# A change to a kernel

A Trainium2 kernel in Tile. Each change is traced through the code before it is run; then its result is given, and at the end why.

## The inputs

From the reference program:

~~~python
D_MODEL = 2048
BATCH = 1
SEQ = 256
DEPTH = 1
DEC_BATCH = 8
DEC_SEQ = 4
PAST_LEN = 2048
PAGE_SIZE = 128
MIX_WIDTH = D_MODEL
ATTN_WIDTH = MIX_WIDTH // 2
HG_WIDTH = MIX_WIDTH - ATTN_WIDTH
QK_DIM = 64
V_DIM = 2 * QK_DIM
ATTN_HEADS = ATTN_WIDTH // V_DIM
ATTN_KV_HEADS = ATTN_HEADS // 2
ATTN_GROUP = ATTN_HEADS // ATTN_KV_HEADS
HG_EXPAND = 128
HG_V_DIM = 128
HG_HEADS = HG_WIDTH // HG_V_DIM
HG_F_DIM = HG_HEADS * HG_EXPAND
Q_COLS = ATTN_HEADS * 2 * QK_DIM
K_COLS = ATTN_KV_HEADS * 2 * QK_DIM
V_COLS = ATTN_KV_HEADS * V_DIM
IN_COLS = Q_COLS + K_COLS + V_COLS + 2 * HG_F_DIM + 2 * HG_WIDTH
Q_BLOCK = 128
HG_CHUNK = 64
N_GROUPS = 4
EXPERTS_PER_GROUP = 4
N_EXPERTS = N_GROUPS * EXPERTS_PER_GROUP
TOP_K_INNER = 2
D_FF_EXPERT = D_MODEL // 4
NORM_EPS = 1e-6
ALIBI_MAX_BIAS = 8.0
kernel_name = "hymba_diffattn_hgrn2_hmoe_step"
~~~

The reference program's inputs, by name, type and shape:

~~~text
x_prompt: float32 [1, 256, 2048]
x_sample: float32 [8, 4, 2048]
cache_k: float32 [1, 160, 128, 4, 128]
cache_v: float32 [1, 160, 128, 4, 128]
state_hgrn: float32 [1, 8, 8, 128, 128]
page_table: int32 [8, 16]
c_prompt: float32 [1, 2048]
c_sample: float32 [8, 2048]
norm1_g: float32 [1, 2048]
norm2_g: float32 [1, 2048]
w_ada: float32 [1, 2048, 12288]
b_ada: float32 [1, 12288]
w_in: float32 [1, 2048, 6144]
q_norm_g: float32 [1, 64]
k_norm_g: float32 [1, 64]
lambda_q1: float32 [1, 64]
lambda_k1: float32 [1, 64]
lambda_q2: float32 [1, 64]
lambda_k2: float32 [1, 64]
subln_g: float32 [1, 128]
hg_lower_bound: float32 [2, 1024]
hg_norm_g: float32 [1, 128]
w_out: float32 [1, 2048, 2048]
w_router_group: float32 [1, 2048, 4]
b_router_group: float32 [1, 4]
w_router_expert: float32 [1, 4, 2048, 4]
b_router_expert: float32 [1, 4, 4]
w_exp_gate: float32 [1, 16, 2048, 512]
w_exp_up: float32 [1, 16, 2048, 512]
w_exp_down: float32 [1, 16, 512, 2048]
~~~

## The kernel

This version passes the check below. Parts that the changes do not touch are left out, as marked.

~~~python
from contextlib import ExitStack, contextmanager
from itertools import islice
import numpy as np
import concourse.bass as bass
import concourse.tile as tile
import concourse.bacc as bacc
from concourse import mybir
from concourse.bass import ds
F32 = mybir.dt.float32
F32R = mybir.dt.float32r
I32 = mybir.dt.int32
U8 = mybir.dt.uint8
AF = mybir.ActivationFunctionType
OP = mybir.AluOpType
AX = mybir.AxisListType
PSUM = bass.MemoryType.PSUM
D = 2048
KC = 16
NP_TOK = 256
NS_TOK = 32
NT = NP_TOK + NS_TOK
# ... lines 22 to 28 left out
LEVELS = (64, 32, 16, 8, 4, 2, 1)
# ... lines 30 to 55 left out
M3 = 8
# ... lines 57 to 60 left out
def _tables():
# ... lines 62 to 96 left out
    def level(h, q):
        same = (p[:, None] // (2 * h)) == (q // (2 * h))
        return same & (p[:, None] % (2 * h) < h) & (q % (2 * h) >= h)
    every, own = p[None, :], p[:, None] // 32 * 32 + np.arange(32)[None, :]
    ms = [level(64, every), level(32, every), level(2, every), level(1, every), np.eye(128, dtype=bool)]
    ms += [level(h, own) for h in LEVELS[2:]] + [p[:, None] == own]
    return cols, cst, np.ascontiguousarray(np.concatenate(ms, 1).astype(np.float32))
COLS, CST, CMASK = _tables()
def weave(*streams):
    live = [[g, n, 0] for g, n in streams if n]
    while live:
        s = min(live, key=lambda x: x[2] / x[1])
        try:
            next(s[0])
            s[2] += 1
        except StopIteration:
            live.remove(s)
class Step:
    def __init__(self, tc, io):
        self.tc, self.nc, self.io = tc, tc.nc, io
        self.flip = 0
# ... lines 118 to 123 stand in the diff
    def c(self, name, rows=128):
        a, b = COLS[name]
        return self.cst[0:rows, a:b]
    def mm(self, out, lhsT, rhs, start, stop):
        return self.queued(self.nc.tensor.matmul(out, lhsT=lhsT, rhs=rhs, start=start, stop=stop))
    def tr(self, out, in_):
        n = in_.shape[0]
        return self.queued(self.nc.tensor.transpose(out, in_, self.ident[0:n, 0:n]))
    def queued(self, m):
# ... lines 133 to 145 stand in the diff
        yield
        self.visiting = None
    def copy(self, out, in_):
        self.flip ^= 1
        if self.flip:
            self.nc.scalar.copy(out, in_)
        else:
            self.nc.vector.tensor_copy(out, in_)
    def slab(self, kind, shape):
        if kind == "exp" and self.once:
            ring, tag = self.once.pop()
# ... lines 157 to 162 left out
    def load(self, kind, dst, src):
        getattr(self.nc, QUEUE[kind]).dma_start(dst, src)
# ... lines 165 to 176 left out
    def misc(self, name):
        return self.bank("misc", name)
# ... lines 179 to 184 left out
    def start(self, const, small):
        nc, io = self.nc, self.io
        self.first = small
# ... lines 188 to 193 left out
        self.cmask = const.tile([128, CMASK.shape[1]], U8, name="cmask")
# ... lines 195 to 211 left out
        nc, io, small = self.nc, self.io, self.first
# ... lines 213 to 243 left out
        nc, io, small = self.nc, self.io, self.first
# ... lines 245 to 267 left out
        nc, io = self.nc, self.io
# ... lines 269 to 289 left out
        self.hT = self.mix.tile([128, KC, NT], F32, tag="mixT", name="hT")
# ... lines 291 to 316 left out
        row = self.mod.tile([128, 256], F32, name="row01", tag="row")
# ... lines 318 to 343 left out
    def ada(self, g):
        nc = self.nc
        row = self.mod.tile([128, 512], F32, name=f"mrow{g}", tag="row3" if g == 3 else "row")
        self.mrow[g] = row
        pm = self.bank("pm", "pm")
        for k in range(KC):
# ... lines 350 to 354 left out
            def products(h):
                for j in range(4):
                    self.mm(pm[32 * j:32 * j + 32, 256 * h:256 * h + 256], self.cT[:, k, :],
                            ws[h][:, 256 * j:256 * j + 256], k == 0 and h == 1, False)
# ... lines 359 to 368 left out
        if g < 5:
# ... lines 370 to 374 left out
            src = p.rearrange("p (h c j r) -> p h c j r", h=2, c=2, j=4)[:, :, :, :, 0:9]
# ... lines 376 to 383 left out
    def modulated(self):
        self.mt[0], self.mt[1] = (self.first.tile([128, KC, 9], F32, name=f"mt{g}") for g in range(2))
        hi, lo = (self.parts.tile([128, KC, NT], F32R, name=n) for n in ("hhi", "hlo"))
        hs = self.soon.tile([128, KC, NS_TOK], F32, name="hs")
        return hi, lo, hs
    def modulate(self, q, src):
# ... lines 390 to 392 left out
        hi, lo, hs = src
        ks = slice(q * 4, q * 4 + 4)
        for kc in range(q * 4, q * 4 + 4):
# ... lines 396 to 398 left out
            else:
                nc.vector.tensor_scalar(v, v, a[:, kc, 0:1], b[:, kc, 0:1], op0=OP.mult, op1=OP.add)
        v = h[:, ks, 256:288].rearrange("p k (b t) -> p k b t", t=4)
        w = hs[:, ks, :].rearrange("p k (b t) -> p k b t", t=4)
        bc = lambda m: m[:, ks, 1:9][:, :, :, None].to_broadcast([128, 4, 8, 4])
# ... lines 404 to 406 left out
        self.split(h[:, ks, :], hi[:, ks, :], lo[:, ks, :])
    def split(self, x, hi, lo):
        with self.tc.high_priority(offset=PRIO):
            self.nc.scalar.copy(hi, x)
            self.nc.vector.tensor_sub(lo, x, hi.bitcast(F32))
# ... lines 412 to 418 stand in the diff
        self.split(w.rearrange("p a b -> p (a b)"), hi, lo)
        return hi, lo
    def by_tokens(self, wname, blk, src, done):
        hi, lo, hs = src
        ps = {}
        def make(s):
# ... lines 425 to 429 left out
            def prep():
# ... lines 431 to 433 left out
                for k in range(2):
                    kc = s * 2 + k
                    for j in range(4):
                        self.mm(ps[2][32 * j:32 * j + 32, 0:128], hs[:, kc, :], w[:, k, j * 128:(j + 1) * 128],
# ... lines 438 to 455 left out
    def by_features(self, wname, blk, src, done):
        hi, lo = src[0:2]
# ... lines 458 to 462 left out
        def make(hs, s, ps):
# ... lines 464 to 471 left out
            def main():
                if s == 0:
                    ps.extend([self.acc("pf0"), self.acc("pf1")])
                for j in range(2):
                    for k in range(4):
                        kc = s * 4 + k
                        c0 = k * 256 + j * 128
                        self.mm3(ps[j][:, 0:NT], [x[:, c0:c0 + 128] for x in box["p"]],
                                 [hi[:, kc, :], lo[:, kc, :]], kc == 0, kc == KC - 1)
                    if s == 3:
                        after(done, hs * 2 + j, ps[j][:, 0:NT])
            return fetch, prep, main
        return [make(hs, s, ps) for hs, ps in ((0, []), (1, [])) for s in range(4)]
    def run(self, jobs, stops=()):
        nf = np_ = 0
        for i, (_, _, main) in enumerate(jobs):
            lim = min([x for x in stops if x > i] + [len(jobs)])
            while nf < min(i + 1 + AHEAD_JOBS, len(jobs)):
                jobs[nf][0]()
                nf += 1
            while np_ < min(i + 1 + AHEAD_PREP, lim):
# ... lines 493 to 498 stand in the diff
    def head_norm(self, x, n, out):
        nc = self.nc
        sq = self.wk.tile([128, 512], F32, tag="sq", name="sq")
# ... lines 502 to 504 left out
        nc.vector.tensor_reduce(ss[:, 0:n], sq[:, 0:n * 64].rearrange("p (g d) -> p g d", d=64), axis=AX.X, op=OP.add)
# ... lines 506 to 508 left out
    def got_k(self, p0, p1, p2):
        nc, io = self.nc, self.io
# ... lines 511 to 513 left out
        for i, p in enumerate((p0, p1)):
# ... lines 515 to 526 left out
        flat = kn[:, 0:2, :].rearrange("p g d -> p (g d)")
# ... lines 528 to 533 left out
        nc, io = self.nc, self.io
# ... lines 535 to 544 left out
    def got_q(self, blk):
        def done(j, p):
# ... lines 547 to 600 left out
    def prompt_attention(self, kv, qT, r, s):
        nc = self.nc
        dist = self.c("dist")
        for i in range(2):
            nk = 128 * (i + 1)
            L = self.wk.tile([128, 2, 2, 256], F32, tag="L", name="L", bufs=2)
# ... lines 607 to 638 left out
            po = self.misc("po")
# ... lines 640 to 644 left out
            on = self.wk.tile([128, 2, 128], F32, tag="on", name="on", bufs=1)
# ... lines 646 to 660 left out
    def got_f(self, half):
        def done(j, p):
# ... lines 663 to 668 left out
            nc.vector.tensor_scalar(self.hk[:, j, :], self.lf[:, j, :], self.noml[:, h:h + 1], self.oml[:, h:h + 1],
                                    op0=OP.mult, op1=OP.add)
            if j % 2:
                for q in (j - 1, j):
                    h = half * 4 + q
                    nc.scalar.activation(self.lf[:, q, :], self.lf[:, q, :], AF.Ln, bias=self.lb[:, h:h + 1],
                                         scale=self.oml[:, h:h + 1])
                for q in (j - 1, j):
                    for c in range(2):
                        v = self.lf[:, q, c * 128:(c + 1) * 128]
                        nc.vector.tensor_tensor_scan(v, self.ones, v, 0.0, op0=OP.mult, op1=OP.add)
# ... lines 680 to 682 left out
        return done
    def got_hq(self, half):
        def done(j, p):
            nc = self.nc
            if j == 0:
                self.hq = self.hga.tile([128, 4, NT], F32, name="hq", tag="hq")
# ... lines 689 to 697 stand in the diff
        v = lambda a: a.rearrange("p a (m z h) -> p a m z h", z=2, h=h)
        X, G_, K_, Q_ = v(x), v(G), v(k), v(q)
        hd, m = X.shape[1], X.shape[2]
        for a in range(hd):
            ref = G_[:, a, :, 0, h - 1:h].to_broadcast([128, m, h])
            nc.vector.tensor_sub(X[:, a, :, 0, :], ref, G_[:, a, :, 0, :])
            nc.vector.tensor_sub(X[:, a, :, 1, :], G_[:, a, :, 1, :], ref)
        nc.scalar.activation(x, x, AF.Exp)
        for a in range(hd):
            nc.vector.tensor_mul(X[:, a, :, 0, :], X[:, a, :, 0, :], K_[:, a, :, 0, :])
            nc.vector.tensor_mul(X[:, a, :, 1, :], X[:, a, :, 1, :], Q_[:, a, :, 1, :])
    def intra(self, half, pr):
        nc = self.nc
        if pr == 0:
            self.AT = [None, None, None]
            self.qG = self.hg.tile([128, 4, 160], F32, name="qG", tag="qG")
            self.kd = self.hg.tile([128, 2, 4, 128], F32, name="kd", tag="kd")
            self.eg = self.hg.tile([128, 4, 2], F32, name="eg", tag="eg")
        hs = slice(pr * 2, pr * 2 + 2)
        G, k, q = (a[:, hs, 0:256] for a in (self.lf, self.hk, self.hq))
        A = self.hg.tile([128, 2, 2, 128], F32, name="A", tag="A", bufs=2)
        nc.gpsimd.memset(A, 0.0)
        self.AT[pr] = A
# ... lines 721 to 732 stand in the diff
                    if h > 16:
                        cs = slice(c * 128, (c + 1) * 128)
                        self.mm(p[:, o * 128:(o + 1) * 128], l[:, a, cs], r[:, a, cs], True, True)
                        continue
                    for j in range(4):
                        cs = slice(c * 128 + j * 32, c * 128 + j * 32 + 32)
                        self.mm(p[32 * j:32 * j + 32, o * 32:(o + 1) * 32], l[:, a, cs], r[:, a, cs], True, True)
            if h > 16:
                nc.vector.copy_predicated(flat, self.cmask[:, i * 128:(i + 1) * 128][:, None, :].to_broadcast([128, 4, 128]),
                                          p.rearrange("p (a t) -> p a t", a=4))
# ... lines 743 to 748 stand in the diff
        e = self.hg.tile([128, 2, 256], F32, name="X", tag="X", bufs=2)
        for a in range(2):
            Gc = G[:, a, :].rearrange("p (c t) -> p c t", c=2)
            nc.vector.tensor_sub(e[:, a, :].rearrange("p (c t) -> p c t", c=2),
# ... lines 753 to 758 stand in the diff
                self.tr(p[:, (a * 2 + c) * 128:(a * 2 + c + 1) * 128], e[:, a, c * 128:(c + 1) * 128])
        self.copy(self.kd[:, :, hs, :].rearrange("p c a k -> p a c k"), p.rearrange("p (a c k) -> p a c k", a=2, c=2))
        nc.scalar.activation(self.qG[:, hs, 0:128], G[:, :, 128:256], AF.Exp)
        nc.vector.tensor_mul(self.qG[:, hs, 0:128], self.qG[:, hs, 0:128], q[:, :, 128:256])
        nc.scalar.activation(self.eg[:, hs, :], G[:, :, 127::128], AF.Exp)
    def intra_sample(self, half):
        nc = self.nc
        G, k, q = (a[:, :, 256:288] for a in (self.lf, self.hk, self.hq))
        A = self.hg.tile([128, 128], F32, name="As", tag="As")
        nc.gpsimd.memset(A, 0.0)
        self.As = A
        kk = self.hg.tile([128, 4, 32], F32, name="ks", tag="ks")
        qq = self.hg.tile([128, 4, 32], F32, name="qs", tag="qs")
# ... lines 772 to 786 stand in the diff
            nc.vector.tensor_sub(e[:, a, :].rearrange("p (b t) -> p b t", t=4),
# ... lines 788 to 793 stand in the diff
        self.copy(self.kds, p[:, 0:128])
        nc.scalar.activation(self.qG[:, :, 128:160], G, AF.Exp)
        nc.vector.tensor_mul(self.qG[:, :, 128:160], self.qG[:, :, 128:160], q)
        self.egs = self.hg.tile([128, 8, 4], F32, name="egs", tag="egs")
        nc.scalar.activation(self.egs.rearrange("p b h -> p h b"), Gb[:, :, :, 3], AF.Exp)
    def got_hi(self, half):
        def done(j, p):
            nc, io = self.nc, self.io
            if j == 0:
                self.hi = self.hg.tile([128, 1152], F32, name="hi", tag="hi")
                self.his = self.hg.tile([128, 4, 32], F32, name="his", tag="his")
            hi = self.hi
            if j % 2 == 0:
                self.hiT = self.hg.tile([128, 2, 256], F32, name="hiT", tag="X", bufs=2)
            self.copy(self.hiT[:, j % 2, :], p[:, 0:256])
# ... lines 809 to 849 stand in the diff
            ring, tag, bufs = ((self.hg, "st", STB), (self.cc, "kTc", KTB))[half and s < 2]
            st = ring.tile([128, 2, 4, 128], F32, tag=tag, name="st", bufs=bufs)
            for b in range(2):
                self.nc.sync.dma_start(st[:, b], self.io["state_hgrn"][0, s * 2 + b, half * 4:half * 4 + 4]
                                       .rearrange("h k v -> k h v"))
            self.states.append(st)
            yield
    def with_states(self, half, jobs):
        fetch, prep, main = jobs[0]
        def first():
            fetch()
# ... lines 861 to 903 stand in the diff
        w = n * 32
        g = self.mixT[:, 8 + half * 4:12 + half * 4, t0:t0 + w]
        self.nc.vector.scalar_tensor_tensor(g, t[:, 0:4 * w].rearrange("p (h t) -> p h t", h=4), self.hgain, g,
                                            op0=OP.mult, op1=OP.mult)
    def got_hg(self, half):
        def done(j, p):
            nc = self.nc
            g = self.mixT[:, 8 + half * 4 + j, :]
            nc.scalar.activation(g, p, AF.Tanh, scale=0.5)
            nc.vector.scalar_tensor_tensor(g, g, 1.0, p, op0=OP.add, op1=OP.mult)
        return done
    def pages(self, name, who):
        nc = self.nc
        src = self.io[name][0].rearrange("n p k d -> n p (k d)")
        n = src.shape[0]
        load = lambda q: nc.sync.value_load(self.ptab[0:1, q:q + 1], min_val=0, max_val=n - 1)
        if len(self.paged) > 1:
            with self.tc.issue_after(self.paged[-2]):
                regs = [load(q) for q in who]
# ... lines 923 to 929 left out
    def cache(self):
        nc = self.nc
        st = lambda name: self.small.tile([128, 1], F32, tag=name, name=name, bufs=3)
# ... lines 933 to 936 left out
        def new_tokens(pr):
# ... lines 938 to 942 left out
            L = self.cc.tile([128, 512], F32, tag="Lc", name="Lc", bufs=2)
# ... lines 944 to 952 left out
        def new_values(pr, L):
# ... lines 954 to 957 left out
            po = self.bank("cp", "poc")
# ... lines 959 to 968 left out
        def turned(w):
            kT = self.cc.tile([128, KV, 256], F32, tag="kTc", name="kTc", bufs=KTB)
            ts = [self.bank("ck", "pkc") for _ in range(2)]
            for k2, t in enumerate(ts):
                for k in range(2):
                    for q in range(2):
                        kk = 2 * k2 + k
# ... lines 976 to 979 left out
        def products(i, par, kT):
            pr, s = items[i]
            if par == 0:
                pls[i] = self.bank("cl", "plc")
            for h in (1, 0):
                for k in range(KV):
                    self.mm(pls[i][32 * k:32 * k + 32, h * 256:(h + 1) * 256], self.qB[:, 2 * pr + par, k, :],
                            kT[h][:, k, :], par == 0 and h == 1, par == 1 and h == 0)
        def weigh(i):
            pr, s = items[i]
            m, tot = run[pr]
            L = self.cc.tile([128, 512], F32, tag="Lc", name="Lc", bufs=2)
# ... lines 992 to 1044 left out
        pls, al, L, pT, po, wv = {}, {}, {}, {}, {}, {}
# ... lines 1046 to 1100 left out
    def router_weights(self, const):
        nc, io = self.nc, self.io
# ... lines 1103 to 1109 left out
        for i in range(20):
            src = a[0:16, i:512:4] if i < 4 else b[0:16, (i // 4 - 1) * 512 + i % 4:(i // 4) * 512:4]
# ... lines 1112 to 1117 left out
    def token_rows(self, g):
        t = self.ex.tile([128, 5, 512], F32, name=f"rows{g}")
        row = self.mrow[g]
# ... lines 1121 to 1134 left out
        self.copy(t[:, 4, :], p)
        yield t
    def mrow_at(self, k, j):
        return k % 2 * 2 + j // 2, k // 2 * 256 + j % 2 * 128
    def xs(self, i, cb):
# ... lines 1140 to 1144 left out
    def add_gated(self, ga, i, cb, p, eng):
# ... lines 1146 to 1149 left out
        x = self.xs(i, cb)
        eng.tensor_add(x, x, t[:, 0:n])
    def hs(self, i, cb):
        return self.h2[:, i * 2048 + cb * 512:i * 2048 + (cb + 1) * 512] if i < 2 else self.h2[:, 4096 + cb * 128:4224 + cb * 128]
# ... lines 1154 to 1160 stand in the diff
                for j in self.by_features("w_out", cb, src, lambda k, p, cb=cb: self.mixed(cb * 4 + k, p))]
        return self.run([jobs[i] for i in (0, 1, 2, 4, 5, 6, 3, 7)] + jobs[8:])
    def mixed(self, kc, p):
        nc = self.nc
        ga, A = self.mt[2], self.mt[4]
# ... lines 1166 to 1173 left out
        nc.vector.scalar_tensor_tensor(x, p[:, 0:256], ga[:, kc, 0:1], x, op0=OP.mult, op1=OP.add)
# ... lines 1175 to 1177 left out
        nc.scalar.activation(self.hA[:, k, :], x, AF.Copy, scale=A[:, kc, 0:1])
        nc.vector.tensor_mul(by_seq(self.hAs[:, k, :]), by_seq(xq), bc(A))
# ... lines 1180 to 1197 left out
    def residual(self, ring):
        nc, io = self.nc, self.io
# ... lines 1200 to 1232 left out
        self.h2 = self.mix.tile([128, 4608], F32, tag="mixT", name="h2")
    def by_rows(self):
        self.x = [self.ex.tile([128, 1024], F32, tag="x", name="x", bufs=4) for i in range(4)]
        self.x.append(self.ex.tile([128, 512], F32, name="x2"))
# ... lines 1237 to 1291 left out
    def route(self):
# ... lines 1293 to 1302 left out
        nc.vector.tensor_tensor(eq, lgg, mx.to_broadcast([128, 3, 4]), op=OP.is_equal)
# ... lines 1304 to 1319 left out
        flat = sel.rearrange("p i e -> p (i e)")
# ... lines 1321 to 1352 left out
    def onehot(self, pos, comb, ne, w):
# ... lines 1354 to 1359 left out
        flat = oh.rearrange("p i e w -> p i (e w)")
# ... lines 1361 to 1364 left out
        return flat, ohw.rearrange("p i e w -> p i (e w)")
    def onehot_t(self, ohw, sfx="", bufs=2):
        nc = self.nc
        p = self.misc("pohw")
        for i in range(3):
            n = 128 if i < 2 else 32
            self.tr(p[:, i * 128:i * 128 + n], ohw[0:n, i])
        ohT = self.ex.tile([128, NT], F32R, tag="ohT" + sfx, name="ohT", bufs=bufs)
        cs = self.ex.tile([128, 1], F32, tag="cs", name="cs", bufs=3)
        nc.vector.tensor_reduce(cs, p[:, 0:NT], axis=AX.X, op=OP.add)
        nc.vector.tensor_scalar(ohT, p[:, 0:NT], 0.0, None, op0=OP.is_gt)
        return ohT, cs
    def gather(self, oh, g, q):
        p = self.misc("pg")
        for k in range(4):
            kc = q * 4 + k
            o = p[:, k * 128:(k + 1) * 128]
            for i in range(2):
                c0 = i * 2048 + kc * 128
                self.mm(o, self.h2[:, c0:c0 + 128], oh[:, i, :], i == 0, False)
# ... lines 1385 to 1391 stand in the diff
    def weigh_up(self, sa, pu, cs):
        self.nc.vector.scalar_tensor_tensor(sa, sa, cs, pu, op0=OP.mult, op1=OP.mult)
    def turned(self, sa):
        p = self.misc("pht")
        for k in range(4):
            self.tr(p[:, k * 128:(k + 1) * 128], sa[:, k * 128:(k + 1) * 128])
        hT = self.ex.tile([128, 4, 128], F32, tag="hidT", name="hidT", bufs=2)
        self.copy(hT.rearrange("p k s -> p (k s)"), p)
        return hT
    def parts_y(self, py):
        hi, lo = (self.ex.tile([128, 512], F32R, tag=n, name=n, bufs=2) for n in ("yhi", "ylo"))
        self.nc.scalar.copy(hi, py)
        self.nc.vector.tensor_sub(lo, py, hi.bitcast(F32))
        return hi, lo
    def scatter(self, ys, ohT, ga, cb):
        nc = self.nc
        for i in range(2):
            p = self.misc("psc")
            for n, y in enumerate(ys):
# ... lines 1411 to 1413 left out
        own = ohT.bitcast(F32)[:, 256:288]
# ... lines 1415 to 1418 left out
    def fetches(self):
        nc, io = self.nc, self.io
        for pr in range(8):
# ... lines 1422 to 1427 left out
            for cb, n in self.down_parts(pr):
                for k in range(0, 4, 2 // n):
                    for e in (2 * pr, 2 * pr + 1):
                        w = self.slab("exp", [2, 512])
                        src = io["w_exp_down"][0, e, k * 128:(k + 2 // n) * 128, cb * 512:(cb + n) * 512]
# ... lines 1433 to 1444 left out
    def experts(self):
        nc, io = self.nc, self.io
# ... lines 1447 to 1456 left out
        def product(ps, pr, rest=None):
            for s in range(8):
                if rest and s % 2 == 0:
                    next(rest)
                ws = [self.fetch(), self.fetch()]
                for k in range(2):
                    kc = s * 2 + k
                    for e, r in enumerate(halves):
# ... lines 1465 to 1467 left out
        def scattered():
            while late:
                late.pop(0)()
        self.in_order = True
        pick(0)
        back, gates = self.by_rows(), self.token_rows(5)
        rows(0, 0, 1, 2, 3)
        T[0] = self.onehot_t(W[0])
# ... lines 1476 to 1482 stand in the diff
            ohT, cs = T[pr]
            self.weigh_up(sa, pu, cs)
            if pr < 7:
                rows(pr + 1, 0, 1, 2)
                T[pr + 1] = self.onehot_t(W[pr + 1])
            hT = self.turned(sa)
# ... lines 1489 to 1494 left out
            for cb0, n in self.down_parts(pr):
                pys = [self.acc("py") for _ in range(n)]
                for k in range(0, 4, 2 // n):
                    ws = [self.fetch(), self.fetch()]
                    for i in range(2):
                        py, kk = (pys[i], k) if n == 2 else (pys[0], k + i)
                        for e, r in enumerate(halves):
                            self.mm(py[r, :], hT[:, kk, r], ws[e][:, i, :], kk == 0, kk == 3)
# ... lines 1503 to 1516 left out
        nc, io = self.nc, self.io
# ... lines 1518 to 1523 left out
    def crowded(self, ga):
        tc, nc, io = self.tc, self.nc, self.io
        rv = nc.values_load(self.mosti[0:1, 0:1], min_val=0, max_val=NT)
        with tc.If(rv > CAP):
            e = self.ex.tile([128, 1], F32, name="ecount", tag="ecount")
            nc.vector.memset(e, 0.0)
            with tc.For_i(0, 16, 1) as ei:
                one = self.ex.tile([128, 16], F32, name="one", tag="one")
                nc.vector.tensor_scalar(one, self.c("iota")[:, 0:16], e, None, op0=OP.is_equal)
                pick = []
                for nm, src in (("pe1", self.posm), ("ce1", self.comb)):
                    t = self.ex.tile([128, 3, 16], F32, name=nm + "t", tag=nm + "t")
                    v = self.ex.tile([128, 3, 1], F32, name=nm, tag=nm)
                    nc.vector.tensor_mul(t, src, one[:, None, :].to_broadcast([128, 3, 16]))
                    nc.vector.tensor_reduce(v, t, axis=AX.X, op=OP.add)
                    pick.append(v)
                for base in (CAP, CAP + 128):
                    pos = self.ex.tile([128, 3, 1], F32, name="posb", tag="posb")
                    nc.vector.tensor_scalar(pos, pick[0], float(base), None, op0=OP.subtract)
                    oh, ohw = self.onehot(pos, pick[1], 1, 128)
                    ohT, cs = self.onehot_t(ohw, "x", 1)
                    pa, pu = self.acc("pa"), self.acc("pu")
                    for q in range(4):
                        hp = self.ex.tile([128, 4, 128], F32, tag="sa", name="hpx", bufs=1)
                        self.gather(oh, hp, q)
                        for k in range(4):
                            kc = q * 4 + k
                            for nm, ps in (("w_exp_gate", pa), ("w_exp_up", pu)):
                                w = self.de.tile([128, 512], F32, tag="hAb", name="wx", bufs=2)
# ... lines 1553 to 1559 stand in the diff
                        py = self.acc("py")
                        for k in range(4):
                            w = self.de.tile([128, 512], F32, tag="hAb", name="wx", bufs=2)
                            nc.sync.dma_start(w, io["w_exp_down"][0, ds(ei, 1), k * 128:(k + 1) * 128,
# ... lines 1564 to 1566 left out
                nc.vector.tensor_scalar(e, e, 1.0, None, op0=OP.add)
def chain(*gens):
    for g in gens:
        yield from g
def body(tc, nc, io, stop=None):
# ... lines 1572 to 1575 left out
        more = {"space": space} if space else {"side": side, "reuse_waits": "tile"}
        return tc.tile_pool(name=name, bufs=bufs, **more)
    def some(gen, n):
        return islice(gen, n), n
    with pool("const") as const, pool("ring0", bufs=R0) as r0, pool("ring1", bufs=R1) as r1, \
# ... lines 1581 to 1593 left out
        with pool("first") as s.first:
# ... lines 1595 to 1597 left out
            src = s.modulated()
            kk, vv = tok(2, s.got_k), tok(3, s.got_v)
            kv = [j for q in range(4) for j in kk[2 * q:2 * q + 2] + vv[2 * q:2 * q + 2]]
            early = s.run(kv + feat(0, s.got_q(0)) + feat(1, s.got_q(1)), (4, 8, 12))
            first = s.ada_quarter(0)
# ... lines 1603 to 1626 left out
        with pool("keep") as s.keep, pool("hga") as s.hga, pool("cc") as s.cc:
            s.use("attn")
            s.mixT = s.mix.tile([128, KC, NT], F32, tag="mixT", name="mixT")
            cache, mods = s.cache(), chain(s.ada(2), s.ada(3), s.ada(4), s.ada(5))
            with pool("att") as s.att, pool("wk") as s.wk:
                weave((early, 20), some(mods, M0))
                s.use("mid", pages=[r1] * R1 + [r2] * R2)
                weave((s.run(heads(0, "f")), 8), some(cache, C1))
            soon.close()
            with pool("hg") as s.hg:
                rest = s.run(heads(0, ORDER[0][1:]) + heads(1, ORDER[1]))
                weave(some(rest, H1), (cache, 69 - C1))
                s.use("late", ada=[r2] * R2 + [r1] * R1)
# ... lines 1640 to 1646 stand in the diff
            return
        with pool("de") as s.de, pool("ring3", bufs=R3) as r3:
            s.residual((r3, "w3"))
            weave((out, 25), some(mods, M4))
# ... lines 1651 to 1654 left out
            with pool("ex", "right") as s.ex:
                s.norm2()
                s.route()
                for _ in mods:
# ... lines 1659 to 1675 left out
    io = {n: nc.dram_tensor(n, a.shape, mybir.dt.from_np(a.dtype), kind="ExternalInput").ap() for n, a in arrays.items()}
    for n, shape in _OUTS:
        io[n] = nc.dram_tensor(n, shape, F32, kind="ExternalOutput").ap()
# ... lines 1679 to 1682 left out
~~~

## The check

Each version is built for the chip and then run in the instruction-level simulator with its race detector on. The run must end, and the outputs must be finite and agree with the reference within bounds. A version can fail by a data race, a semaphore race, a deadlock, NaN or inf, wrong values, a read of memory that it has not written, or a refusal by the build. The simulator fills memory that was never written with NaN and refuses most reads of bytes that still belong to an earlier tile. Tile gives a tile its slot at its first write; tiles of one tag take their slots in the order in which the code first writes them, while other ready work may be reordered; a deadlock over slots is found when the kernel is built. The race detector takes semaphore waits and drains, with what follows from them, as order. Queue order serves between TensorE's matmuls and transposes, except in the row-tile case below; on another engine it does not order a compute instruction's write after an earlier compute instruction's read, whatever the distance. It also counts as data races, when nothing orders them, two engines on one PSUM bank and 32-partition quadrant, reads included; two matmuls from different row tiles of one tiling mode into one bank and quadrant; and two Pool instructions in which different Q7 cores both read or both write the same 16 partitions, the cores being counted from each operand's start partition. A wait on an engine's compute instruction covers its earlier compute instructions. Most reads of SBUF or PSUM bytes last written under another tensor's name are refused, padding included.

## Change 1, to the kernel above

~~~diff
--- before.py
+++ after.py
@@ -118,6 +118,7 @@
         self.turns, self.nslab, self.nbank = {}, {}, {}
         self.pending, self.once = [], []
         self.in_order, self.visiting = False, None
+        self.behind, self.aside, self.last_main = False, ([], []), None
     def dump(self, name, ap):
         if name in self.io:
             self.nc.sync.dma_start(self.io[name], ap)
@@ -133,13 +134,25 @@
         if self.in_order:
             return self.tc.keep_in_program_order(m)
         if self.visiting:
-            first = self.visiting[0]
-            if first is None:
+            if self.visiting[0] is None:
                 self.visiting[0] = m.ins
             else:
-                self.tc.add_manual_dep(m.ins, first.name, mybir.DependencyInfo(
-                    mybir.DependencyClass.NoSync, mybir.DependencyReason.DATA), reason="visit")
+                self.put_behind(m, self.visiting[0])
+        elif self.behind:
+            self.put_behind(m, self.last_main)
         return m
+    def put_behind(self, m, first):
+        self.tc.add_manual_dep(m.ins, first.name, mybir.DependencyInfo(
+            mybir.DependencyClass.NoSync, mybir.DependencyReason.DATA), reason="queued behind")
+    def tick(self):
+        self.behind = self.last_main is not None
+        for chains in self.aside:
+            while chains and next(chains[0], self) is self:
+                chains.pop(0)
+        self.behind = False
+    def finish_aside(self):
+        while any(self.aside):
+            self.tick()
     @contextmanager
     def visit(self):
         self.visiting = [None]
@@ -412,7 +425,7 @@
     def mm3(self, out, l, r, start, stop):
         self.mm(out, l[0], r[0], start, False)
         self.mm(out, l[0], r[1], False, False)
-        self.mm(out, l[1], r[0], False, stop)
+        self.last_main = self.mm(out, l[1], r[0], False, stop).ins
     def parts_of(self, w):
         hi = self.wh.tile([128, 1024], F32R, tag="wh", name="wh", bufs=WH)
         lo = self.wh.tile([128, 1024], F32R, tag="wl", name="wl", bufs=WH)
@@ -493,6 +506,7 @@
                 jobs[np_][1]()
                 np_ += 1
             main()
+            self.tick()
             yield
             while self.pending:
                 self.pending.pop(0)()
@@ -689,9 +703,9 @@
             nc.scalar.activation(self.hq[:, j, :], p, AF.Tanh, scale=0.5)
             nc.vector.scalar_tensor_tensor(self.hq[:, j, :], self.hq[:, j, :], 1.0, p, op0=OP.add, op1=OP.mult)
             if j % 2:
-                self.intra(half, j // 2)
+                self.aside[0].append(self.intra(half, j // 2))
             if j == 3:
-                self.intra_sample(half)
+                self.aside[1].append(self.intra_sample(half))
         return done
     def level(self, x, h, n, G, k, q):
         nc = self.nc
@@ -721,12 +735,14 @@
         flat = A.rearrange("p a c t -> p (a c) t")
         near = self.hg.tile([128, 4, 32], F32, name="near", tag="Xs", bufs=2)
         nc.gpsimd.memset(near, 0.0)
-        for i, h in enumerate(LEVELS + (0,)):
+        def decayed(h):
+            if not h:
+                return k, q
+            x = self.hg.tile([128, 2, 256], F32, name="X", tag="X", bufs=2)
+            self.level(x, h, 256, G, k, q)
+            return x, x
+        def products(i, h, l, r):
             p = self.misc("pA")
-            if h:
-                x = self.hg.tile([128, 2, 256], F32, name="X", tag="X", bufs=2)
-                self.level(x, h, 256, G, k, q)
-            l, r = (x, x) if h else (k, q)
             for a in range(2):
                 for c in range(2):
                     o = a * 2 + c
@@ -743,6 +759,15 @@
             else:
                 nc.vector.copy_predicated(near, self.nmask[:, i:i + 1, :].to_broadcast([128, 4, 32]),
                                           p[:, 0:128].rearrange("p (a t) -> p a t", a=4))
+        levels = LEVELS + (0,)
+        ready = [decayed(h) for h in levels[0:2]]
+        yield
+        for i in range(0, 8, 2):
+            for n in range(2):
+                products(i + n, levels[i + n], *ready[n])
+            if i < 6:
+                ready = [decayed(h) for h in levels[i + 2:i + 4]]
+                yield
         for j in range(4):
             b = slice(32 * j, 32 * j + 32)
             nc.gpsimd.tensor_copy(flat[b, :, b], near[b])
@@ -753,6 +778,7 @@
                                  Gc[:, :, 127:128].to_broadcast([128, 2, 128]), Gc)
         nc.scalar.activation(e, e, AF.Exp)
         nc.vector.tensor_mul(e, e, k)
+        yield
         p = self.misc("pkd")
         for a in range(2):
             for c in range(2):
@@ -772,15 +798,17 @@
         nc.vector.tensor_copy(kk, k)
         nc.vector.tensor_copy(qq, q)
         flat = lambda a: a.rearrange("p h t -> p (h t)")
-        for i, h in ((2, 2), (3, 1), (4, 0)):
-            p = self.misc("pAs")
-            if h:
-                x = self.hg.tile([128, 4, 32], F32, name="Xs", tag="Xs", bufs=2)
-                self.level(x, h, 32, G, k, q)
-                self.mm(p[:, 0:128], flat(x), flat(x), True, True)
-            else:
-                self.mm(p[:, 0:128], flat(kk), flat(qq), True, True)
-            nc.vector.copy_predicated(A, self.cmask[:, i * 128:(i + 1) * 128], p[:, 0:128])
+        xs = []
+        for h in (2, 1):
+            x = self.hg.tile([128, 4, 32], F32, name="Xs", tag="Xs", bufs=2)
+            self.level(x, h, 32, G, k, q)
+            xs.append((x, x))
+        yield
+        p = self.misc("pAs")
+        for i, (l, r) in enumerate(xs + [(kk, qq)]):
+            self.mm(p[:, i * 128:(i + 1) * 128], flat(l), flat(r), True, True)
+        for i in range(3):
+            nc.vector.copy_predicated(A, self.cmask[:, (i + 2) * 128:(i + 3) * 128], p[:, i * 128:(i + 1) * 128])
         e = self.hg.tile([128, 4, 32], F32, name="Xs", tag="Xs", bufs=2)
         Gb = G.rearrange("p h (b t) -> p h b t", t=4)
         for a in range(4):
@@ -788,6 +816,7 @@
                                  Gb[:, a, :, 3:4].to_broadcast([128, 8, 4]), Gb[:, a])
         nc.scalar.activation(e, e, AF.Exp)
         nc.vector.tensor_mul(e, e, k)
+        yield
         p = self.misc("pkds")
         self.tr(p[:, 0:128], flat(e))
         self.kds = self.hg.tile([128, 128], F32, name="kds", tag="kds")
@@ -809,41 +838,121 @@
             nc.vector.tensor_copy(self.his[:, j, :], p[:, 256:288])
             if j % 2 == 0:
                 return
-            q = self.misc("phi")
-            for c in range(2):
-                for a in range(2):
-                    self.tr(q[:, (c * 2 + a) * 128:(c * 2 + a + 1) * 128], self.hiT[:, a, c * 128:(c + 1) * 128])
-            self.copy(hi[:, 0:1024].rearrange("p (c h) -> p c h", c=2)[:, :, (j - 1) * 128:(j + 1) * 128],
-                      q.rearrange("p (c h) -> p c h", c=2))
-            if j < 3:
-                return
+            self.aside[1].append(self.hi_rows(j, self.hiT))
+            if j == 3:
+                self.aside[1].append(self.outputs(half))
+        return done
+    def hi_rows(self, j, hiT):
+        hi = self.hi
+        yield
+        q = self.misc("phi")
+        for c in range(2):
+            for a in range(2):
+                self.tr(q[:, (c * 2 + a) * 128:(c * 2 + a + 1) * 128], hiT[:, a, c * 128:(c + 1) * 128])
+        self.copy(hi[:, 0:1024].rearrange("p (c h) -> p c h", c=2)[:, :, (j - 1) * 128:(j + 1) * 128],
+                  q.rearrange("p (c h) -> p c h", c=2))
+        if j == 3:
             q = self.misc("phi")
             self.tr(q[:, 0:128], self.his.rearrange("p h t -> p (h t)"))
             self.copy(hi[:, 1024:1152], q[:, 0:128])
-            col = lambda h, c=0: slice(c * 512 + h * 128, c * 512 + (h + 1) * 128)
-            po = self.misc("po0")
+            yield
+    def outputs(self, half):
+        nc, io = self.nc, self.io
+        hi = self.hi
+        col = lambda h, c=0: slice(c * 512 + h * 128, c * 512 + (h + 1) * 128)
+        po = self.misc("po0")
+        for h in range(4):
+            self.mm(po[:, col(h)], self.AT[h // 2][:, h % 2, 0, :], hi[:, col(h)], True, True)
+        on = self.normed(po, 4)
+        pS = self.misc("pS1")
+        for h in range(4):
+            self.mm(pS[:, col(h)], self.kd[:, 0, h, :], hi[:, col(h)], True, True)
+        S = self.hg.tile([128, 4, 128], F32, name="S", tag="S")
+        self.copy(S.rearrange("p h d -> p (h d)"), pS)
+        yield
+        po = self.misc("po1")
+        for h in range(4):
+            self.mm(po[:, col(h)], self.AT[h // 2][:, h % 2, 1, :], hi[:, col(h, 1)], True, False)
+            self.mm(po[:, col(h)], self.qG[:, h, 0:128], S[:, h, :], False, True)
+        self.gated(half, on, 4, 0)
+        on = self.normed(po, 4)
+        pS = self.misc("pS2")
+        for h in range(4):
+            self.mm(pS[:, col(h)], self.kd[:, 1, h, :], hi[:, col(h, 1)], True, True)
+        for h in range(4):
+            nc.vector.scalar_tensor_tensor(S[:, h, :], S[:, h, :], self.eg[:, h, 1:2], pS[:, col(h)],
+                                           op0=OP.mult, op1=OP.add)
+        nc.gpsimd.dma_start(io["new_state_prompt"][0, 0, half * 4:half * 4 + 4].rearrange("h k v -> k h v"), S)
+        yield
+        hiq = hi[:, 1024:1152]
+        self.gated(half, on, 4, 128)
+        if half:
+            yield from self.sample_out(half, hiq)
+            him = self.own_rows(hiq, 0)
+        else:
+            him = self.own_rows(hiq, 0)
+            yield
+        for s in range(4):
+            yield from self.new_states(half, s, him)
+            if s < 3:
+                him = self.own_rows(hiq, s + 1)
+            if not half and s < 2:
+                yield from self.from_states(s + 2)
+            yield
+        if not half:
+            yield from self.sample_out(half, hiq)
+    def own(self, s):
+        return self.c("cm")[:, s * 2:s * 2 + 2][:, :, None].to_broadcast([128, 2, 128])
+    def own_rows(self, hiq, s):
+        r = self.hg.tile([128, 4, 128], F32, name="him", tag="X", bufs=2)
+        self.nc.vector.tensor_mul(r[:, 0:2], hiq[:, None, :].to_broadcast([128, 2, 128]), self.own(s))
+        return r
+    def from_states(self, *who):
+        nc = self.nc
+        for s in who:
+            if len(self.states) <= s:
+                next(self.fetching_states)
+            if s == 0:
+                self.osum = self.hg.tile([128, 128], F32, name="osum", tag="osum")
+            st = self.states[s]
+            yield
+            p = self.misc("pi")
             for h in range(4):
-                self.mm(po[:, col(h)], self.AT[h // 2][:, h % 2, 0, :], hi[:, col(h)], True, True)
-            self.o_norm(half, po, 4, 0)
-            pS = self.misc("pS1")
-            for h in range(4):
-                self.mm(pS[:, col(h)], self.kd[:, 0, h, :], hi[:, col(h)], True, True)
-            S = self.hg.tile([128, 4, 128], F32, name="S", tag="S")
-            self.copy(S.rearrange("p h d -> p (h d)"), pS)
-            po = self.misc("po1")
-            for h in range(4):
-                self.mm(po[:, col(h)], self.AT[h // 2][:, h % 2, 1, :], hi[:, col(h, 1)], True, False)
-                self.mm(po[:, col(h)], self.qG[:, h, 0:128], S[:, h, :], False, True)
-            self.o_norm(half, po, 4, 128)
-            pS = self.misc("pS2")
-            for h in range(4):
-                self.mm(pS[:, col(h)], self.kd[:, 1, h, :], hi[:, col(h, 1)], True, True)
-            for h in range(4):
-                nc.vector.scalar_tensor_tensor(S[:, h, :], S[:, h, :], self.eg[:, h, 1:2], pS[:, col(h)],
-                                               op0=OP.mult, op1=OP.add)
-            nc.gpsimd.dma_start(io["new_state_prompt"][0, 0, half * 4:half * 4 + 4].rearrange("h k v -> k h v"), S)
-            self.sample_states(half, hi[:, 1024:1152])
-        return done
+                self.mm(p[32 * h:32 * h + 32, 0:256], self.qG[:, h, 128:160], st[:, :, h, :], True, True)
+            r = self.hg.tile([128, 4, 128], F32, name="pim", tag="X", bufs=2)
+            nc.vector.tensor_mul(r[:, 0:2], p[:, 0:256].rearrange("p (b v) -> p b v", b=2), self.own(s))
+            if s:
+                nc.vector.tensor_add(r[:, 0], r[:, 0], self.osum)
+            nc.vector.tensor_add(self.osum, r[:, 0], r[:, 1])
+            for h in (0, 2):
+                v = st[:, :, h:h + 2, :]
+                nc.gpsimd.tensor_mul(v, v, self.egs[:, s * 2:s * 2 + 2, h:h + 2][:, :, :, None].to_broadcast([128, 2, 2, 128]))
+    def new_states(self, half, s, him):
+        nc = self.nc
+        st = self.states[s]
+        for h in range(4):
+            q = slice(32 * h, 32 * h + 32)
+            p = self.misc("pSs")
+            self.mm(p[:, 0:256], self.kds[q, :], him[q, 0:2].rearrange("p b v -> p (b v)"), True, True)
+            v = st[:, :, h, :]
+            nc.vector.tensor_add(v, v, p[:, 0:256].rearrange("p (b v) -> p b v", b=2))
+            if h == 1 and not half:
+                yield
+        for b in range(2):
+            nc.gpsimd.dma_start(self.io["new_state_sample"][0, s * 2 + b, half * 4:half * 4 + 4].rearrange("h k v -> k h v"),
+                                st[:, b])
+    def sample_out(self, half, hiq):
+        nc = self.nc
+        po = self.misc("pos")
+        self.mm(po[:, 0:128], self.As, hiq, True, True)
+        nc.vector.tensor_add(self.osum, self.osum, po[:, 0:128])
+        on = self.normed(self.osum, 1)
+        yield
+        self.gated(half, on, 1, 256)
+        if half:
+            ks = slice(12, 16)
+            self.split(self.mixT[:, ks], self.mparts[0][:, ks], self.mparts[1][:, ks])
+            self.whole = True
     def fetch_states(self, half):
         self.states = []
         for s in range(4):
@@ -861,43 +970,13 @@
             self.fetching_states = self.fetch_states(half)
             for _ in islice(self.fetching_states, 4 if half else 2):
                 pass
+            self.aside[1].append(self.from_states(*range(4 if half else 2)))
         return [(first, prep, main)] + jobs[1:]
-    def sample_states(self, half, hiq):
-        nc, io = self.nc, self.io
-        hs = slice(half * 4, half * 4 + 4)
-        cm = self.c("cm")
-        o = self.hg.tile([128, 4, 128], F32, name="osum", tag="S")
-        for s in range(4):
-            if len(self.states) <= s:
-                next(self.fetching_states)
-            st = self.states[s]
-            own = cm[:, s * 2:s * 2 + 2][:, :, None].to_broadcast([128, 2, 128])
-            p = self.misc("pi")
-            for h in range(4):
-                self.mm(p[32 * h:32 * h + 32, 0:256], self.qG[:, h, 128:160], st[:, :, h, :], True, True)
-            r = self.hg.tile([128, 4, 128], F32, name="pim", tag="X", bufs=2)
-            nc.vector.tensor_mul(r[:, 0:2], p[:, 0:256].rearrange("p (b v) -> p b v", b=2), own)
-            nc.vector.tensor_add(o[:, s, :], r[:, 0, :], r[:, 1, :])
-            r = self.hg.tile([128, 4, 128], F32, name="him", tag="X", bufs=2)
-            nc.vector.tensor_mul(r[:, 0:2], hiq[:, None, :].to_broadcast([128, 2, 128]), own)
-            for h in range(4):
-                q = slice(32 * h, 32 * h + 32)
-                p = self.misc("pSs")
-                self.mm(p[:, 0:256], self.kds[q, :], r[q, 0:2].rearrange("p b v -> p (b v)"), True, True)
-                v = st[:, :, h, :]
-                nc.gpsimd.tensor_mul(v, v, self.egs[:, s * 2:s * 2 + 2, h][:, :, None].to_broadcast([128, 2, 128]))
-                nc.vector.tensor_add(v, v, p[:, 0:256].rearrange("p (b v) -> p b v", b=2))
-            for b in range(2):
-                nc.gpsimd.dma_start(io["new_state_sample"][0, s * 2 + b, hs].rearrange("h k v -> k h v"), st[:, b])
-        po = self.misc("pos")
-        self.mm(po[:, 0:128], self.As, hiq, True, True)
-        nc.vector.tensor_add(o[:, 0:2], o[:, 0:2], o[:, 2:4])
-        nc.vector.tensor_add(o[:, 0], o[:, 0], o[:, 1])
-        nc.vector.tensor_add(o[:, 0], o[:, 0], po[:, 0:128])
-        self.o_norm(half, o[:, 0, :], 1, 256)
-    def o_norm(self, half, po, n, t0):
+    def normed(self, po, n):
         on = self.hg.tile([128, 4, 128], F32, name="on", tag="X", bufs=2)
         self.group_norm(po, n, on, 4 * EPS)
+        return on
+    def gated(self, half, on, n, t0):
         t = self.misc("pgt")
         for h in range(n):
             self.tr(t[:, h * 128:(h + 1) * 128], on[:, h, :])
@@ -1154,7 +1233,8 @@
     def out_proj(self):
         nc = self.nc
         src = [self.parts.tile([128, KC, NT], F32R, tag=t, name=n) for t, n in (("hhi", "mhi"), ("hlo", "mlo"))]
-        for q in range(4):
+        self.mparts, self.whole = src, False
+        for q in range(3):
             ks = slice(q * 4, q * 4 + 4)
             self.split(self.mixT[:, ks], src[0][:, ks], src[1][:, ks])
         jobs = [j for cb in range(4)
@@ -1385,7 +1465,7 @@
             self.mm(o, self.h2[:, 4096 + q * 128:4096 + (q + 1) * 128], oh[:, 3 + k, :], False, True)
         self.nc.vector.tensor_add(g, p.rearrange("p (k s) -> p k s", k=4),
                                   self.mt[3][:, q * 4:q * 4 + 4, 0:1].to_broadcast([128, 4, 128]))
-    def gated(self, pa):
+    def silu(self, pa):
         sa = self.ex.tile([128, 512], F32, tag="sa", name="sa", bufs=1)
         self.nc.scalar.activation(sa, pa, AF.Silu)
         return sa
@@ -1476,7 +1556,7 @@
         for pr in range(8):
             pa, pu = self.acc("pa"), self.acc("pu")
             product(pa, pr)
-            sa = self.gated(pa)
+            sa = self.silu(pa)
             if pr < 7:
                 pick(pr + 1)
             product(pu, pr, back if pr == 0 else None)
@@ -1553,7 +1633,7 @@
                                 nc.sync.dma_start(w, io[nm][0, ds(ei, 1), kc * 128:(kc + 1) * 128, :]
                                                   .rearrange("o p c -> p (o c)"))
                                 self.mm(ps, hp[:, k, :], w, kc == 0, kc == KC - 1)
-                    sa = self.gated(pa)
+                    sa = self.silu(pa)
                     self.weigh_up(sa, pu, cs)
                     hT = self.turned(sa)
                     for cb in range(4):
@@ -1640,7 +1720,10 @@
                 weave((rest, 56 - H1), some(mods, M2))
                 out = s.out_proj()
                 s.use("out")
-                weave(some(out, 7), some(mods, M3))
+                weave(some(out, 6), some(mods, M3 * 6 // 7))
+                assert s.whole
+                weave(some(out, 1), some(mods, M3 - M3 * 6 // 7))
+                s.finish_aside()
         s.dump("d_mixT", s.mixT)
         if stop == "B":
             held.close()
~~~

### Trace

1. Hunks in order.
- `__init__`, `queued`: new state `behind`, `aside`, `last_main`; `put_behind` adds NoSync edges; `tick` and `finish_aside` are new.
- `mm3` records `last_main`; `run` calls `tick` after `main()`.
- `got_hq`: `intra` goes to `aside[0]`, `intra_sample` to `aside[1]`.
- `intra`: levels are computed in pairs (tag X, bufs=2), with yields; misc banks `pA`, `pkd`.
- `intra_sample`: two `Xs` tiles, one bank `pAs` for three products.
- `got_hi`: split into `hi_rows`, `outputs`, `from_states`, `new_states`, `sample_out`; new tag `osum`; the Pool multiply moves.
- `with_states` queues `from_states`; `o_norm` becomes `normed` plus `gated`.
- `out_proj` splits only q=0..2; chunks 12:16 are split in `sample_out`.
- The expert `gated` is renamed `silu`; `body` gains `assert s.whole` and `finish_aside`.

2. How far does one tick advance? `while chains and next(chains[0], self) is self: chains.pop(0)`: a yield returns None, so each list advances to one yield, and an exhausted generator hands over within the same tick. `aside[0]` runs before `aside[1]`. Both lists draw on tag X with two slots.

3. Where do `done` calls fall? `by_features` gives 8 jobs, with `after(done, ...)` in jobs 3 (j=0,1) and 7 (j=2,3). `after` is left out; `self.pending` is drained after `tick` and `yield`. `ORDER` is left out too.

4. `intra` by hand, with A the job of the append. It yields five times: after levels 64,32; after products plus levels 16,8; after 4,2; after 1,0; after `e`. It ends on the sixth tick with the `pkd` transposes, `kd`, `qG[:, hs, 0:128]` and `eg`. pr=0 appended at hq job 3 takes ticks A..A+5. pr=1 queues behind it, starts at A+5 and ends at A+10. Within `intra`, products release both X tiles before the next pair is written, so it is consistent alone. Across yields 1, 2 and 3 it holds both X slots, with readers traced a tick later.

5. Does another X user enter while both slots are held? `from_states` allocates `pim` (tag X) and `got_hi` allocates `hiT` (tag X).
Suppose `pim` is first written between `decayed(16), decayed(8)` and their products. Its `tensor_mul` needs a slot freed by `products`, traced later. Those matmuls read x and write a new `pA` bank, and do not read `pim`. Same-tag first writes keep order: x16, x8, pim, x4, x2. x16 is released by its products, pim takes the slot, and pim's readers need only `osum`. A cycle needs `pA` to wait on the bank `pi`, which pim's write releases. With two or more misc banks, `pA` for 16 gets the other bank, x16 frees, pim is written and `pi` frees. With one bank it would deadlock; the bank count is left out.

6. `hiT` is held from j=0 to `hi_rows`, which yields first and transposes a tick or more later. If `hi` follows `hq`, `hiT` is written at about A+8, while pr=1 runs from A+5 to A+10. The X order is then x16, x8, hiT, x4, x2, with `hi_rows` one to two ticks on. x2 needs hiT or x4 released. x4's products precede x2's products and do not need x2, so x4 can be released. A slot cycle is possible only through misc bank order: `phi` and `pA` banks are each released by copies that need no X slot. This chain resolves.

7. `outputs` holds `on` across yields. Half 0, order on X: on0, on1 (written after `gated(on0)` is traced), him0, then him1 and pim in the s loop. At s=0: `new_states` reads him0, him1 is written, then `pim` for s=2 is written while him1 is live; him0 is released by its four matmuls, traced earlier. him1 plus pim make two tiles. him2 is written after him1's readers and pim's readers. This fits, unless half 1's `intra` overlaps: `outputs(0)` takes about 15 ticks, and its pairs would meet him held over ticks. Order him1, x, x', pim: x' waits for him1 or x; both have readers needing only banks. Progress again depends on the left-out bank ring and on NoSync edges, which point only to earlier-traced main matmuls.

8. Is `qG[:, h, 128:160]` written before `from_states` reads it? The writer is the last section of `intra_sample`, which also creates `egs`. Both sit in `aside[1]`, a FIFO. If `with_states` wraps a group after hq, as the `hi` group that consumed the states before, `intra_sample` is ahead in the list. One hazard: `run` fetches ahead by `AHEAD_JOBS`, so `first()` can run earlier than hq's job 7. Then `from_states` would be queued ahead of `intra_sample`. For half 0 `self.egs` would not exist and tracing would raise; for half 1 a stale `self.egs` would be read. Which group `with_states` wraps and the value of `AHEAD_JOBS` are left out, so this stays open.

9. `intra_sample` PSUM: three `True, True` matmuls into columns 0:128, 128:256, 256:384 of one bank. The Trainium skill's "PSUM — Partial Sum Buffer" states that a first matmul clears bits, not data, so earlier results survive; none accumulates. Masks `(i + 2)` match the old 2,3,4 against h=2,1,0. Tag Xs: `near` plus two xs makes three tiles on bufs=2. near (pr=1) is written at A+5, xs at about A+4: order near0, xs2, xs1, near1. xs1 waits for near0 or xs2; xs2's matmul needs only a bank, but `pAs` is held until xs1's product. near0 is released by pr=0's copies at A+4, before `aside[1]` runs. Then near1 waits for xs, and `e` takes the other slot. This resolves.

10. `osum`: s=0 writes `r0 + r1` without reading it; later s add the earlier sum. `sample_out` follows all four s in both halves. `st` is scaled by `egs` after the `pi` matmuls read it and before `new_states` adds, as before. The two Pool multiplies cover partitions 0..127 with operands starting at 0, so each Q7 core keeps its own 16 partitions.

11. `pSs`: four row tiles, each with its own `self.misc("pSs")` tile, as in the removed code. `po1` pairs start and stop per head before the next first matmul, unchanged.

12. `out_proj`: jobs 0,1,2,4,5,6 read kc 0..11; job 3 reads 12..15 and runs seventh, after `assert s.whole`. Chunks 8:12 need `outputs(0)` finished, which precedes half 1 in the FIFO. For half 1 the tail after hi job 7 is about 4 (`hi_rows`) + 2 + 1 ticks to the split; at most 6 out ticks remain if hi is last, more if hg follows. The assert turns a shortfall into a build error. hg's write of `mixT` before `gated` also rests on `ORDER`.

13. Weighing: no printed line gives a certain fault. The open risks are a slot cycle on tag X or misc banks (deadlock), then the queue order of `from_states`, then the assert. The riskiest new access is job 3's read of `mparts[:, 12:16]`, closed by `assert s.whole`. The forecast is a pass, with deadlock as the leading alternative.

Verdict before the run: it passes the check (chance of passing: 57 in 100).

### Result

The version passed the check. It also gave the right result on a Trainium2 chip.

## Why change 1 passed

A near version failed with a data race:

~~~text
PsumBankConflict: PSUM bank conflict (core 0): PE WRITE(pSs_7930) and the earlier PE WRITE(pSs_7930) both use PSUM bank 1, partitions 0-31, and nothing orders them: the earlier instruction is PE instruction #3678 and engine PE is only synchronized with PE instructions through #3625. PSUM collision: two Tensor Engine matmuls from different row tiles (stationary operands at SBUF partitions 0 and 32, tiling mode 32x128) write the same PSUM bank quadrant (partitions 0-127 and 0-127) without ordering. The PE array runs different row tiles of one tiling mode concurrently; on trn2 this is NRT error 1004 (PSUM_COLLISION) at 4 or more fp32 columns per matmul and silently wrong sums at 1-2 columns.
[cut]
~~~

From that version to this one:

~~~diff
--- before.py
+++ after.py
@@ -894,5 +894,5 @@
             yield
         for s in range(4):
-            self.new_states(half, s, him)
+            yield from self.new_states(half, s, him)
             if s < 3:
                 him = self.own_rows(hiq, s + 1)
@@ -931,12 +931,12 @@
         nc = self.nc
         st = self.states[s]
-        for h2 in (0, 2):
+        for h in range(4):
+            q = slice(32 * h, 32 * h + 32)
             p = self.misc("pSs")
-            for h in (h2, h2 + 1):
-                q = slice(32 * h, 32 * h + 32)
-                self.mm(p[:, (h - h2) * 256:(h - h2 + 1) * 256], self.kds[q, :],
-                        him[q, 0:2].rearrange("p b v -> p (b v)"), True, True)
-            v = st[:, :, h2:h2 + 2, :]
-            nc.vector.tensor_add(v, v, p.rearrange("p (h b v) -> p b h v", h=2, b=2))
+            self.mm(p[:, 0:256], self.kds[q, :], him[q, 0:2].rearrange("p b v -> p (b v)"), True, True)
+            v = st[:, :, h, :]
+            nc.vector.tensor_add(v, v, p[:, 0:256].rearrange("p (b v) -> p b v", b=2))
+            if h == 1 and not half:
+                yield
         for b in range(2):
             nc.gpsimd.dma_start(self.io["new_state_sample"][0, s * 2 + b, half * 4:half * 4 + 4].rearrange("h k v -> k h v"),
~~~

The place most open to breaking is `new_states`. Each product takes its stationary operand `self.kds[q, :]` from SBUF partitions 0, 32, 64, 96 for h = 0..3, four different row tiles, and each writes all 128 PSUM partitions.

The rule is in the Trainium skill, "PSUM — Partial Sum Buffer": different row tiles must not access one bank at the same time, and software has to keep them apart. The check does not accept TensorE queue order across row tiles of one tiling mode that write one bank and quadrant.

The near version called `p = self.misc("pSs")` once per `h2`, and `for h in (h2, h2 + 1)` wrote columns 0:256 and 256:512 of that 512-column bank. The message names this pair: two PE writes of `pSs_7930`, operands at partitions 0 and 32, bank 1, with #3678 beyond the last synchronized #3625. Disjoint columns do not help. Message and skill page agree on error 1004 from 4 fp32 columns; these matmuls write 256. That version on a chip: not run.

This version keeps `p = self.misc("pSs")` inside `for h in range(4)`, so each row tile has its own tile. A later tile reusing the bank waits for the earlier tile's release, which follows the `tensor_add` that waited on that matmul. The removed `sample_states` had the same protection. The `pi` matmuls share a bank safely: same row tile, disjoint output quadrants.

The trace in hindsight. The forecast was right. Step 11 decided it, "each with its own `self.misc("pSs")` tile", though briefly, leaning on the removed code, and without ranking it the main risk.

Step 4 holds: `intra` yields five times, pr=0 ends on its sixth tick, and pr=1, appended at A+4, takes over in that tick and runs from A+5 to A+10. By that count step 6 misplaces `hiT`: an append and a `hiT` write both fall in their job's `main()`, before its tick, and the tick of A+7 is the third of pr=1, which writes x4 and x2, so a `hiT` written at A+8 comes after x2 and before x1, not before x4. Step 12 miscounts "about 4 (`hi_rows`) + 2 + 1": `hi_rows` for j=3 yields twice, and `outputs` for half 1 yields three times before the split, the last in `sample_out`, so with nothing else queued the split falls on the sixth tick.

Steps 3, 5 to 9 and 12 rested on left-out lines (`after`, `ORDER`, `AHEAD_JOBS`, the misc bank count). The pass settles them: no slot cycle on X or Xs, `from_states` read valid `qG` and `egs`, `assert s.whole` held.

To carry over. When a change regroups matmuls of one tiling mode whose stationary operands start at different 32-partition offsets and whose outputs share a 32-partition quadrant, check that each row tile writes its own PSUM tile or is separated by a wait or an explicit drain. Disjoint columns of one bank and TensorE queue order do not separate them.
